# A change to a kernel

A Trainium2 kernel in raw Bass. Each change is traced through the code before it is run; then its result is given, and at the end why.

## The inputs

From the reference program:

~~~python
D_MODEL = 1024
BATCH = 1
SEQ = 256
DEPTH = 1
EPS = 1e-5
NEG_INF = -1e30
A_HEADS = 8
A_HEAD_DIM = 64
A_WIDTH = A_HEADS * A_HEAD_DIM
A_PATTERNS = ((128, 1), (512, 4), (2048, 16))
A_QBLOCK = 64
B_HEADS = 8
B_NOPE = 64
B_ROPE = 32
B_V = 64
B_WIDTH = B_HEADS * B_V
Q_LORA = 256
KV_LORA = 128
ROPE_THETA = 10000.0
B_QBLOCK = 128
OFF_QA = 0
OFF_KA = OFF_QA + A_WIDTH
OFF_VA = OFF_KA + A_WIDTH
OFF_CQ = OFF_VA + A_WIDTH
OFF_CKV = OFF_CQ + Q_LORA
OFF_KR = OFF_CKV + KV_LORA
OFF_GA = OFF_KR + B_ROPE
OFF_GB = OFF_GA + D_MODEL
IN_COLS = OFF_GB + D_MODEL
N_EXPERTS = 32
TOP_K = 4
D_EXPERT = D_MODEL
SWIGLU_LIMIT = 7.0
SWIGLU_ALPHA = 1.702
MOE_BLOCK = 256
kernel_name = "hybrid_dilated_mla_moe_encoder"
_drawn_inputs = setup_inputs
def setup_inputs(seed: int = 0) -> dict:
    key = jax.random.key(seed)
    ks = jax.random.split(key, 20)
    n = jax.random.normal
    f = jnp.float32
    return {
        "x": n(ks[0], (BATCH, SEQ, D_MODEL), f),
        "norm1_g": 1.0 + 0.02 * n(ks[1], (DEPTH, D_MODEL), f),
        "w_in": n(ks[2], (DEPTH, D_MODEL, IN_COLS), f) * D_MODEL ** -0.5,
        "q_a_norm_g": 1.0 + 0.02 * n(ks[3], (DEPTH, Q_LORA), f),
        "kv_a_norm_g": 1.0 + 0.02 * n(ks[4], (DEPTH, KV_LORA), f),
        "w_uq": n(ks[5], (DEPTH, Q_LORA, B_HEADS, B_NOPE + B_ROPE), f) * Q_LORA ** -0.5,
        "w_uk": n(ks[6], (DEPTH, KV_LORA, B_HEADS, B_NOPE), f) * KV_LORA ** -0.5,
        "w_uv": n(ks[7], (DEPTH, KV_LORA, B_HEADS, B_V), f) * KV_LORA ** -0.5,
        "w_a_out": n(ks[8], (DEPTH, A_WIDTH, D_MODEL), f) * A_WIDTH ** -0.5,
        "w_b_out": n(ks[9], (DEPTH, B_WIDTH, D_MODEL), f) * B_WIDTH ** -0.5,
        "w_o": n(ks[10], (DEPTH, D_MODEL, D_MODEL), f) * D_MODEL ** -0.5,
        "norm2_g": 1.0 + 0.02 * n(ks[11], (DEPTH, D_MODEL), f),
        "w_router": n(ks[12], (DEPTH, D_MODEL, N_EXPERTS), f) * D_MODEL ** -0.5,
        "b_router": 0.01 * n(ks[13], (DEPTH, N_EXPERTS), f),
        "w_gate_up": n(ks[14], (DEPTH, N_EXPERTS, D_MODEL, 2 * D_EXPERT), f) * D_MODEL ** -0.5,
        "b_gate_up": 0.02 * n(ks[15], (DEPTH, N_EXPERTS, 2 * D_EXPERT), f),
        "w_down": n(ks[16], (DEPTH, N_EXPERTS, D_EXPERT, D_MODEL), f) * D_EXPERT ** -0.5,
        "b_down": 0.02 * n(ks[17], (DEPTH, N_EXPERTS, D_MODEL), f),
        "final_g": 1.0 + 0.02 * n(ks[18], (D_MODEL,), f),
    }
def setup_inputs(seed=0):
    import zlib
    import numpy as np
    out = dict(_drawn_inputs(seed))
    spreads = {}
    factors = {'q_a_norm_g': 8.0,
     'kv_a_norm_g': 5.21,
     'b_gate_up': 5.153,
     'b_down': 24.136,
     'final_g': 24.584,
     'norm2_g': 3.252,
     'b_router': 4.075}
    for name, (base, spread) in spreads.items():
        noise = np.random.default_rng([zlib.crc32(name.encode()), seed]).standard_normal(out[name].shape)
        drawn = base * np.exp(spread * noise) if base else spread * noise
        out[name] = __import__('jax').numpy.asarray(drawn.astype(out[name].dtype))
    for name, factor in factors.items():
        out[name] = (out[name] * factor).astype(out[name].dtype)
    return out
~~~

## The kernel

This version passes the check below. Parts that the changes do not touch are left out, as marked.

~~~python
import math
from contextlib import ExitStack
import numpy as np
import concourse.bass as bass
from concourse import mybir
F32 = mybir.dt.float32
I32 = mybir.dt.int32
ALU = mybir.AluOpType
ACT = mybir.ActivationFunctionType
AX_X = mybir.AxisListType.X
P = 128
D = 1024
SEQ = 256
TT = SEQ // P
KT = D // P
# ... lines 16 to 18 left out
AW = HEADS * HD
# ... lines 20 to 23 left out
OFF_LATENT = 3 * AW
OFF_GATES = OFF_LATENT + LATENT
# ... lines 26 to 30 left out
E = 32
TOP = 4
F = D
LIMIT, ALPHA = 7.0, 1.702
CAP = 64
ROUNDS = SEQ // CAP
BANK = 512
SLOT = 2048
RING = 24
LATE = 16
FRONT = [("latent", 2), ("qk", 4), ("v", 2), ("uq", 1), ("uk", 1), ("uv", 1), ("gates", 8), ("out", 4), ("wo", 4)]
FIRST = {}
for _name, _n in FRONT:
    FIRST[_name] = sum(n for _, n in FRONT[:len(FIRST)])
N_FRONT = sum(n for _, n in FRONT)
# ... lines 46 to 54 stand in the diff
    inv = 10000.0 ** (-np.arange(0, ROPE, 2, dtype=np.float32) / ROPE)
    ang = np.arange(SEQ, dtype=np.float32)[:, None] * inv[None, :].astype(np.float32)
    cos, sin = np.cos(ang), np.sin(ang)
    rope_cos = np.concatenate([cos, cos], 1).reshape(TT, P, ROPE).transpose(1, 0, 2).reshape(P, -1)
    rope_sin = np.concatenate([sin, -sin], 1).reshape(TT, P, ROPE).transpose(1, 0, 2).reshape(P, -1)
    slot = np.arange(CAP)
# ... lines 61 to 67 stand in the diff
    log_count = np.where(count > 0, np.log(np.maximum(count, 1)), NEG)
    parts = {"ident": ident, "slots": slots, "fold": fold, "cos": rope_cos, "sin": rope_sin, "before": before,
             "ones": ones, "dist": dist, "log_count": log_count}
    at, place = 0, {}
    for name, a in parts.items():
        place[name] = (at, a.shape[1])
        at += a.shape[1]
    return np.concatenate([a.astype(np.float32) for a in parts.values()], 1), place
# ... lines 76 to 78 left out
def pack_front(w_in, w_uq, w_uk, w_uv, w_a_out, w_b_out, w_o):
    slots = list(rows_of(w_in[:, OFF_LATENT:OFF_GATES], 4)) + list(rows_of(w_in[:, 0:2 * AW], 2))
    slots += list(rows_of(w_in[:, 2 * AW:3 * AW], 4))
    slots += list(rows_of(w_uq.reshape(Q_RANK, -1), 2)) + [w_uk.reshape(KV_RANK, -1), w_uv.reshape(KV_RANK, -1)]
    for g in range(8):
        slots += list(rows_of(w_in[:, OFF_GATES + g * 2 * P:OFF_GATES + (g + 1) * 2 * P], KT))
    for half in range(2):
        for w in (w_a_out, w_b_out):
            slots += list(rows_of(w[:, half * BANK:(half + 1) * BANK], 4))
    slots += list(rows_of(w_o, 2))
    packed = np.zeros((len(slots), P, SLOT), np.float32)
# ... lines 90 to 92 left out
def pack_experts(w_gate_up, w_down):
    ups = w_gate_up.reshape(E, KT // SPAN, SPAN, P, 2 * F).transpose(0, 1, 3, 2, 4).reshape(-1, P, SPAN * SLOT)
    downs = w_down.reshape(E, KT, P, D).transpose(0, 2, 1, 3).reshape(-1, P, SPAN * SLOT)
    return np.ascontiguousarray(ups), np.ascontiguousarray(downs)
def build(nc, x, norm1_g, q_a_norm_g, kv_a_norm_g, norm2_g, w_router, b_router, b_gate_up, b_down, final_g,
          front_slots, up_units, down_units, table, out):
    place = constants()[1]
    table_width = sum(n for _, n in place.values())
    fixed_width, front_width = place["cos"][0], place["dist"][0]
    with ExitStack() as ctx:
        def sb(name, shape, dt=F32):
            return ctx.enter_context(nc.sbuf_tensor(name, shape, dt))
        def sem(name):
            return ctx.enter_context(nc.semaphore(name))
        ring = sb("ring", [P, RING, SLOT])
        work = sb("work", [P, 7040])
        const = sb("const", [P, fixed_width])
        g1 = sb("g1", [P, KT])
        gq = sb("gq", [P, Q_RANK // P])
        gkv = sb("gkv", [P, 1])
        g2_col = sb("g2_col", [P, KT])
        eps = sb("eps", [P, 8])
# ... lines 115 to 121 stand in the diff
        def shaped(v, *shape):
            if len(shape) == 2:
                v = v.rearrange("p (a b) -> p a b", a=shape[0])
# ... lines 125 to 128 left out
        def view(area, at, *shape):
            at += late[area][0] * SLOT
            return shaped(flat[:, at:at + int(np.prod(shape))], *shape)
        def held(at, *shape):
            return shaped(work[:, at:at + int(np.prod(shape))], *shape)
        hT = held(0, KT, SEQ)
        scrap = held(0, TT, D)
# ... lines 136 to 148 left out
        gateT = view("g", 0, 2 * KT, SEQ)
        x2T = view("g", 2048, KT, SEQ)
# ... lines 151 to 154 left out
        log_count = view("p", 1024 + SEQ + P, SEQ + P)
        bias_tables = view("p", 1024, 2 * (SEQ + P))
        kr, kr_b, kr_c = (view("p", 1792 + n * TT * ROPE, TT, ROPE) for n in range(3))
# ... lines 158 to 168 stand in the diff
        expert_row = held(6912, 2, CAP)
        g2 = held(2048, D)
        tables = held(3072, front_width - fixed_width)
        router_w = held(3456, KT, E)
        router_b = held(3712, E)
        part_rows = held(3744, TT, P)
        logits, struck = (held(4000 + n * TT * (E + TOP), TT, E + TOP) for n in range(2))
        best, strike = (held(4144 + n * TT * 8, TT, 8) for n in range(2))
        chosen, expo = (held(4176 + n * TT * E, TT, E) for n in range(2))
        gf = flat[:, PER_EXPERT * SLOT:PER_EXPERT * SLOT + D]
        final = shaped(flat[:, (PER_EXPERT + 1) * SLOT:(PER_EXPERT + 2) * SLOT], TT, D)
        def cst(name):
            a, n = place[name]
            return const[:, a:a + n] if a < fixed_width else tables[:, a - fixed_width:a - fixed_width + n]
        ident = cst("ident")
        cos2 = cst("cos").rearrange("p (t n) -> p t n", t=TT)
        sin2 = cst("sin").rearrange("p (t n) -> p t n", t=TT)
        slots, before, ones, fold = (cst(n) for n in ("slots", "before", "ones", "fold"))
        ps = ctx.enter_context(nc.psum_tensor("ps", [P, 8, BANK], F32))
        GATE, UP, Y, MIX = 4, 5, 6, 7
# ... lines 189 to 193 left out
        loaded = [sem(f"slot_loaded{s}") for s in range(RING)]
        grouped = [sem(f"group_loaded{g}") for g in range(RING // SPAN)]
        freed = sem("ring_freed")
# ... lines 197 to 213 left out
        x2_ready, x2_sq, h2_ready = sem("x2_ready"), sem("x2_squares"), sem("h2_ready")
        x2T_ps, x2T_v, x2T_a = sem("x2T_ps"), sem("x2T_vector"), sem("x2T_scalar")
        router_ready = sem("router_ready")
        part_done, part_ready, logit_done, top_ready, expo_ready = sem("part_done"), sem("part_ready"), sem("logit_done"), sem("top_ready"), sem("expo_ready")
# ... lines 218 to 230 stand in the diff
        fin_sq, fin_ready, s_out = sem("fin_squares"), sem("fin_ready"), sem("stored")
        x_rows = x[0].rearrange("(t p) d -> p t d", p=P)
        out_rows = out[0].rearrange("(t p) d -> p t d", p=P)
        up_rows = up_units.rearrange("s p n -> p s n")
        down_rows = down_units.rearrange("s p n -> p s n")
        front_rows = front_slots.rearrange("s p n -> p s n")
        def slot(n, *shape):
            return shaped(ring[:, n % LATE, 0:int(np.prod(shape))], *shape)
        def front_loads(at):
# ... lines 240 to 245 stand in the diff
            widths = {"latent": 4 * LATENT, "uq": 2 * HEADS * QK_B, "uk": HEADS * NOPE, "uv": HEADS * HD}
            front = []
            for name, count in FRONT:
# ... lines 249 to 251 left out
            for t in range(TT):
                sp.dma_start(xrow[:, t:t + 1, :], x_rows[:, t:t + 1, :]).then_inc(s_x[t], 16)
            with nc.allow_non_contiguous_dma(reason="norm weights as columns, 1k words"):
                sp.dma_start(g1[:, :], norm1_g[0].rearrange("(k p) -> p k", p=P)).then_inc(s_g1, 16)
            for n, (dst, src) in enumerate(front):
                if n >= LATE:
                    sp.wait_ge(freed, n - LATE + 1)
                sp.dma_start(dst, src).then_inc(loaded[n % LATE], 16)
# ... lines 260 to 267 stand in the diff
            def after_front(ats):
                for at in ats:
                    sp.wait_ge(freed, max(range(at, N_FRONT, LATE)) + 1)
                    expert_load(0, at)
            after_front(range(11, 16))
            after_front(range(0, 2))
            sp.wait_ge(s_done, 2 * HEADS)
            for at in (16, 17):
                expert_load(0, at)
            after_front(range(2, 3))
            sp.wait_ge(pv_done, HEADS)
            for at in (18, 19):
                expert_load(0, at)
            after_front(range(3, 7))
            sp.wait_ge(ab_done, KT)
            expert_load(0, 20)
            after_front(range(7, 11))
            expert_load(0, 21)
            sp.wait_ge(part_done, TT)
            expert_load(0, 22)
            sp.wait_ge(opened, 1)
            expert_load(0, 23)
# ... lines 290 to 303 stand in the diff
            sp.wait_ge(over_ready, 1)
            any_over = sp.value_load(over[0:1, ROUNDS * E:ROUNDS * E + 1])
            with sp.If(any_over > 0):
                done = sp.alloc_register("over_done_sp")
                sp.reg_mov(done, 0)
                with sp.Fori(1, ROUNDS) as r:
                    with sp.Fori(0, E) as e:
                        need = sp.value_load(over[0:1, bass.ds(r * E + e, 1)])
                        with sp.If(need > 0):
                            k = sp.snap(done)
                            row, low = sp.snap(e * (UP_SLOTS // SPAN)), sp.snap(e * (DOWN_SLOTS // SPAN))
                            sp.reg_add(done, done, 1)
                            sp.wait_ge(scattered, k + 1)
                            for j in range(UP_SLOTS // SPAN):
                                sp.dma_start(ring[:, SPAN * j:SPAN * (j + 1), :], up_rows[:, bass.ds(row + j, 1), :]).then_inc(v_loaded, 16)
                            for j in range(DOWN_SLOTS // SPAN):
                                at = UP_SLOTS + SPAN * j
                                sp.dma_start(ring[:, at:at + SPAN, :], down_rows[:, bass.ds(low + j, 1), :]).then_inc(v_loaded, 16)
                        sp.nop()
                sp.nop()
            sp.nop()
        @block.gpsimd
        def _(pool):
# ... lines 327 to 336 left out
            def turn(rows, a, b, heads):
                nonlocal steps
                half = ROPE // 2
                if heads:
                    c, s = (t.unsqueeze(2).to_broadcast([P, TT, HEADS, ROPE]) for t in (cos2, sin2))
                else:
                    c, s = cos2, sin2
                pool.tensor_tensor(a, rows, c, ALU.mult).then_inc(pool_step, 1)
                pool.tensor_tensor(b, rows, s, ALU.mult).then_inc(pool_step, 1)
                steps += 2
                pool.wait_ge(pool_step, steps)
                if heads:
                    pool.tensor_tensor(rows[:, :, :, 0:half], a[:, :, :, 0:half], b[:, :, :, half:ROPE], ALU.add)
                    return pool.tensor_tensor(rows[:, :, :, half:ROPE], a[:, :, :, half:ROPE], b[:, :, :, 0:half], ALU.add)
                pool.tensor_tensor(rows[:, :, 0:half], a[:, :, 0:half], b[:, :, half:ROPE], ALU.add)
                return pool.tensor_tensor(rows[:, :, half:ROPE], a[:, :, half:ROPE], b[:, :, 0:half], ALU.add)
            pool.wait_ge(s_const, 32)
            pool.wait_ge(kr_ready, 1)
            turn(kr, kr_c, kr_b, False).then_inc(pool_step, 1)
# ... lines 356 to 367 left out
            turn(qb.rearrange("p t (h e) -> p t h e", h=HEADS)[:, :, :, NOPE:QK_B], rope_a, rope_b, True).then_inc(roped, 1)
            pool.wait_ge(pv_done, HEADS)
            pool.memset(y_e, 0.0).then_inc(cleared, 1)
            pool.memset(routing[:, :, :], 0.0).then_inc(moe_zero, 1)
            pool.memset(logits[:, :, E:E + TOP], BIG).then_inc(moe_zero, 1)
            pool.memset(strike[:, :, TOP:8], BIG).then_inc(moe_zero, 1)
# ... lines 374 to 380 left out
        def _(act):
# ... lines 382 to 403 left out
            for t in range(TT):
                act.wait_ge(freed, through("latent"))
# ... lines 406 to 408 left out
            act.wait_ge(freed, through("qk"))
# ... lines 410 to 420 left out
            def take_probsT(k):
                act.wait_ge(pT_ps, k + 1)
                act.activation(probsT[:, k % 2], ps[:, 2 + k % 2, :].rearrange("p (a b) -> p a b", a=TT), ACT.Copy).then_inc(pT_ready, 1)
            exps(0)
            exps(1)
            act.wait_ge(freed, through("v"))
# ... lines 427 to 429 left out
            for p in range(HEADS // 2):
# ... lines 431 to 435 left out
                if p < 2:
                    act.wait_ge(*((uq_half, 1), (freed, through("uq")))[p])
                    act.activation(qb[:, p, 0:5 * QK_B], ps[:, 6, 0:5 * QK_B], ACT.Copy)
                    act.activation(qb[:, p, 5 * QK_B:], ps[:, 7, 0:3 * QK_B], ACT.Copy).then_inc(qb_ready, 1)
                else:
                    act.wait_ge(freed, through(("uk", "uv")[p - 2]))
# ... lines 442 to 447 left out
            for p in range(HEADS // 2):
                act.wait_ge(bT_ps, 2 * p + 1)
                act.activation(qTb[0:QK_B, 2 * p:2 * p + 2, :], ps[0:QK_B, 4 + (2 * p + 2) % 4, :].rearrange("p (a b) -> p a b", a=2),
                               ACT.Copy).then_inc(bq_ready, 1)
# ... lines 452 to 459 left out
            for q in range(4):
                act.dma_start(up_bias[q * E:(q + 1) * E, :], b_gate_up[0][:, q * BANK:(q + 1) * BANK]).then_inc(s_bias, 16)
            act.dma_start(g2, norm2_g[0:1, :].to_broadcast([P, D])).then_inc(s_bias, 16)
            act.wait_ge(cleared, 2)
            for n in range(2):
                act.dma_start(y_e[n * CAP:n * CAP + E, :], b_down[0][:, n * BANK:(n + 1) * BANK]).then_inc(down_bias_in, 16)
            for n in range(4):
                act.wait_ge(gz_ready, 8)
                act.activation(gateT[:, n:2 * KT:4, :], gateT[:, n:2 * KT:4, :], ACT.Sigmoid).then_inc(gates_on, 1)
            for t in range(TT):
                for n in range(2):
                    act.wait_ge(x2_ready, 2 * t + n + 1)
                    act.activation(scrap[:, t, n * BANK:(n + 1) * BANK], xrow[:, t, n * BANK:(n + 1) * BANK], ACT.Square, scale=D ** -0.5,
                                   accum_out=sums[:, 4 + 2 * t + n:5 + 2 * t + n]).then_inc(x2_sq, 1)
                act.wait_ge(x2T_ps, 2 * t + 2)
                act.activation(x2T[:, 4:8, t * P:(t + 1) * P], ps[:, 2 * t + 1, :].rearrange("p (a b) -> p a b", a=4), ACT.Copy).then_inc(x2T_a, 1)
            act.wait_ge(zeroed, 1)
            act.activation(warm[:, 0:1], eps[:, 0:1], ACT.Exp)
            for t in range(TT):
                act.wait_ge(top_ready, t + 1)
# ... lines 480 to 495 stand in the diff
                    act.wait_ge(gT_done, e + 1)
# ... lines 497 to 511 stand in the diff
                done = act.alloc_register("over_done_act")
                act.reg_mov(done, 0)
                with act.Fori(1, ROUNDS) as r:
                    with act.Fori(0, E) as e:
                        need = act.value_load(over[0:1, bass.ds(r * E + e, 1)])
# ... lines 517 to 525 stand in the diff
                            act.activation(sig, gate_c, ACT.Sigmoid, scale=ALPHA).then_inc(v_sig, 1)
                            act.wait_ge(v_yd, k + 1)
                            act.activation(y_e, ps[:, Y, :], ACT.Copy).then_inc(v_y, 1)
# ... lines 529 to 532 left out
            for t in range(TT):
                for n in range(2):
                    act.wait_ge(*((first_banks, 1), (first_banks, 2), (first_banks, 3), (scattered, 1))[2 * t + n])
                    act.activation(h2[:, t, n * BANK:(n + 1) * BANK], ps[:, 2 * t + n, :], ACT.Square, scale=D ** -0.5,
                                   accum_out=sums[:, 4 + 2 * t + n:5 + 2 * t + n]).then_inc(fin_sq, 1)
            for m in range(2 * TT):
                t, a = m // 2, m % 2 * BANK
                act.wait_ge(fin_ready, m + 1)
                act.dma_start(out_rows[:, t:t + 1, a:a + BANK], final[:, t:t + 1, a:a + BANK]).then_inc(s_out, 16)
            act.wait_ge(s_out, 16 * 2 * TT)
        @block.vector
        def _(dve):
# ... lines 545 to 576 left out
            dve.wait_ge(freed, through("qk"))
# ... lines 578 to 588 left out
            def maxes(k):
                dve.wait_ge(s_done, k + 1)
                b = k % 2
                if k < HEADS:
                    dve.wait_ge(biased, k + 1)
                    for t in range(TT):
                        at = P * (TT - 1 - t)
# ... lines 596 to 612 left out
            def take_gates(g):
                dve.wait_ge(freed, FIRST["gates"] + g + 1)
# ... lines 615 to 633 left out
            dve.tensor_tensor(router_w, router_w, g2_col[:, :].unsqueeze(2).to_broadcast([P, KT, E]), ALU.mult).then_inc(router_ready, 1)
# ... lines 635 to 643 left out
            for d in range(KT):
# ... lines 645 to 649 left out
                dve.tensor_tensor(gateT[:, d, :], gateT[:, d, :], gateT[:, KT + d, :], ALU.add).then_inc(merged, 1)
# ... lines 651 to 655 left out
            def residual(t, n):
                dve.wait_ge(*((wo_done, 1), (wo_done, 1), (wo_done, 2), (freed, through("wo")))[2 * t + n])
# ... lines 658 to 665 left out
            def choose(t):
# ... lines 667 to 676 left out
                dve.tensor_scalar(sums[:, 12 + t:13 + t], best[:, t, 0:1], -1.0, None, ALU.mult).then_inc(top_ready, 1)
# ... lines 678 to 680 left out
                dve.tensor_scalar(chosen[:, t, :], struck[:, t, 0:E], -BIG, None, ALU.is_equal).then_inc(chosen_ready, 1)
            def normed(t, n):
                a = n * BANK
                dve.scalar_tensor_tensor(out=h2[:, t, a:a + BANK], in0=xrow[:, t, a:a + BANK], scalar=sums[:, 2 + t:3 + t], in1=g2[:, a:a + BANK],
                                         op0=ALU.mult, op1=ALU.mult).then_inc(h2_ready, 1)
# ... lines 686 to 702 left out
            stepped(dve.scalar_tensor_tensor(out=struck[:, :, 0:E], in0=counts[:, 0:TT * E].rearrange("p (t e) -> p t e", t=TT),
                                             scalar=1.0, in1=chosen[:, :, :], op0=ALU.add, op1=ALU.mult))
            step_wait()
            def build_places(r):
# ... lines 707 to 713 stand in the diff
                    dve.tensor_scalar(gated[:, b, t, :].rearrange("p (n s) -> p n s", n=2), slots.unsqueeze(1).to_broadcast([P, 2, CAP]), places[:, t, bass.ds(je, 1)], routing[:, t, bass.ds(e, 1)],
                                      ALU.is_equal, ALU.mult)
                return dve.tensor_copy(expert_row[:, b, :], fold[:, bass.ds(e, 1)].to_broadcast([P, CAP]))
            def clamp_gate():
                return dve.tensor_scalar(gate_c, ps[:, GATE, :], LIMIT, None, ALU.min)
            def clamp_up():
# ... lines 720 to 728 stand in the diff
                stepped(dve.tensor_scalar(over[0:1, r * E:(r + 1) * E], counts[0:1, TT * E:(TT + 1) * E], float(CAP * r), None, ALU.is_gt))
# ... lines 730 to 735 stand in the diff
            stepped(dve.tensor_reduce(sums[:, 4:6], expo[:, :, :], AX_X, ALU.add))
            step_wait()
            stepped(dve.reciprocal(sums[:, 6:8], sums[:, 4:6]))
            step_wait()
            for t in range(TT):
                last = dve.tensor_scalar(routing[:, t, 0:E], expo[:, t, :], sums[:, 6 + t:7 + t], None, ALU.mult)
# ... lines 742 to 744 left out
            for n in range(2):
                a = n * CAP
                last = dve.tensor_copy(gated[:, 1, :, a:a + E], routing[:, :, 0:E])
            last.then_inc(first_gates, 1)
            build_gated(0, 0, 0).then_inc(gated_ready, 1)
            dve.wait_ge(first_ps, 1)
            build_gated(1, 1, 1).then_inc(gated_ready, 1)
# ... lines 752 to 757 stand in the diff
                    clamp_gate().then_inc(clamped, 1)
                    dve.wait_ge(clamped, e + 1)
                    dve.wait_ge(clamped2, e + 1)
                    dve.scalar_tensor_tensor(out=up_c, in0=up_c, scalar=1.0, in1=gate_c, op0=ALU.add, op1=ALU.mult).then_inc(raised, 1)
                    dve.wait_ge(raised, e + 1)
                    dve.wait_ge(sig_ready, e + 1)
# ... lines 764 to 770 stand in the diff
            with dve.If(any_over > 0):
                dve.wait_ge(scattered, 1)
                done = dve.alloc_register("over_done_dve")
                dve.reg_mov(done, 0)
                with dve.Fori(1, ROUNDS) as r:
                    with dve.Fori(0, E) as e:
                        need = dve.value_load(over[0:1, bass.ds(r * E + e, 1)])
                        with dve.If(need > 0):
                            k = dve.snap(done)
                            build_picks(0, r * E + e)
                            build_gated(0, e, r * E + e).then_inc(v_pick, 1)
                            dve.wait_ge(v_up, k + 1)
# ... lines 783 to 787 left out
                            dve.scalar_tensor_tensor(out=up_c, in0=up_c, scalar=1.0, in1=gate_c, op0=ALU.add, op1=ALU.mult).then_inc(v_raised, 1)
                            dve.wait_ge(v_raised, k + 1)
                            dve.wait_ge(v_sig, k + 1)
                            dve.tensor_tensor(act_v, up_c, sig, ALU.mult).then_inc(v_act, 1)
                            dve.wait_ge(v_aTd, k + 1)
                            dve.tensor_copy(actT, ps[:, MIX, :]).then_inc(v_aT, 1)
# ... lines 794 to 797 left out
            def last_norm(t, n):
                dve.wait_ge(power, 6 + t)
                dve.scalar_tensor_tensor(out=final[:, t, n * BANK:(n + 1) * BANK], in0=ps[:, 2 * t + n, :], scalar=sums[:, 2 + t:3 + t],
                                         in1=gf[:, n * BANK:(n + 1) * BANK], op0=ALU.mult, op1=ALU.mult).then_inc(fin_ready, 1)
# ... lines 802 to 811 left out
        def _(pe):
            def arrived(n):
                pe.wait_ge(loaded[n % LATE], 16 * (n // LATE + 1))
# ... lines 815 to 821 left out
            for k in range(KT):
# ... lines 823 to 829 left out
                if k == 3:
                    last.then_inc(freed, 1)
            last.then_inc(freed, 1)
            for k in range(KT):
# ... lines 834 to 839 left out
                if k % 2:
                    last.then_inc(freed, 1)
# ... lines 842 to 874 left out
            for k in range(KT):
# ... lines 876 to 885 left out
                if k % 4 == 3:
                    last.then_inc(freed, 1)
            def latent_part(n):
# ... lines 889 to 891 left out
                if n < 2:
# ... lines 893 to 896 left out
                    last.then_inc((uq_half, freed)[n], 1)
# ... lines 898 to 900 left out
                last.then_inc(freed, 1)
# ... lines 902 to 924 left out
            def gates(g):
# ... lines 926 to 933 left out
                last.then_inc(freed, 1)
# ... lines 935 to 960 left out
            mix_out(3, 0).then_inc(freed, 1)
# ... lines 962 to 967 left out
            for d in range(4, KT):
                pe.wait_ge(merged, d - 3)
                last = mix_out(d, 0)
                if d in (4, 7):
                    last.then_inc(freed, 1)
# ... lines 973 to 986 left out
            def add_parts(t):
                pe.wait_ge(part_ready, t + 1)
                pe.matmul(ps[:, 5, t * E:(t + 1) * E], part_rows[:, t, :], fold[:, 0:E], start=True, stop=True).then_inc(logit_done, 1)
# ... lines 990 to 995 left out
            for k in range(KT):
# ... lines 997 to 1001 left out
                if k == 0:
                    last.then_inc(freed, 1)
# ... lines 1004 to 1016 left out
            for k in range(KT):
                last = project(1, k, 1)
                if k % 2:
                    last.then_inc(freed, 1)
# ... lines 1021 to 1026 left out
            counts = ps[:, GATE, P:P + (TT + 1) * E]
            pe.wait_ge(chosen_ready, 1)
            add_parts(1)
            pe.matmul(counts[:, 0:E], before, chosen[:, 0, :], start=True, stop=True, skip_group_check=True)
            pe.matmul(counts[:, 2 * E:3 * E], ones, chosen[:, 0, :], start=True, stop=False, skip_group_check=True)
            pe.matmul(counts[:, E:2 * E], ones, chosen[:, 0, :], start=False, stop=False, skip_group_check=True)
            open_sums(0, 1)
            pe.wait_ge(chosen_ready, 2)
# ... lines 1035 to 1047 stand in the diff
                    last = pe.transpose(ps[:, bank, c * P:(c + 1) * P], rows[:, c * P:(c + 1) * P], ident)
                return last
            def turn_gated(b, bank=MIX):
                for t in range(TT):
                    last = pe.transpose(ps[:, bank, t * P:(t + 1) * P], gated[:, b, t, :], ident)
                return last
            def lhs(rows, k):
                a = k % 4 * P + k // 4 * CAP
# ... lines 1056 to 1065 stand in the diff
                return last
            def up_biases(b):
                for bank, n in ((GATE, 0), (UP, 1), (GATE, 1), (UP, 0)):
                    rows = slice(E * (2 * (bank - GATE) + n), E * (2 * (bank - GATE) + n + 1))
                    pe.matmul(ps[n * CAP:(n + 1) * CAP, bank, :], expert_row[rows, b, :], up_bias[rows, :], start=False, stop=False,
                              skip_group_check=True)
            def down_tile(k, w):
                for n in range(2):
                    last = pe.matmul(ps[n * CAP:(n + 1) * CAP, Y, :], lhs(actT, k), w[:, n * BANK:(n + 1) * BANK],
                                     start=k == 0, stop=k == KT - 1, skip_group_check=True)
                return last
            def scatter(b, n):
                t, half = divmod(n, 2)
# ... lines 1079 to 1131 stand in the diff
            pe.wait_ge(over_ready, 1)
            any_over = pe.value_load(over[0:1, ROUNDS * E:ROUNDS * E + 1])
            with pe.If(any_over > 0):
                done = pe.alloc_register("over_done_pe")
                pe.reg_mov(done, 0)
                with pe.Fori(1, ROUNDS) as r:
                    with pe.Fori(0, E) as e:
                        need = pe.value_load(over[0:1, bass.ds(r * E + e, 1)])
# ... lines 1140 to 1153 stand in the diff
                            pe.wait_ge(v_gT, k + 1)
                            pe.wait_ge(v_act, k + 1)
                            turn(act_v).then_inc(v_aTd, 1)
                            pe.wait_ge(v_aT, k + 1)
                            for j in range(KT):
                                last = down_tile(j, slot(UP_SLOTS + j // 2, 2, D)[:, j % 2, :])
# ... lines 1160 to 1170 left out
def kernel(**inputs):
# ... lines 1172 to 1174 left out
    given = {name: np.ascontiguousarray(inputs[name]) for name in INPUTS}
# ... lines 1176 to 1185 left out
~~~

## The check

Each version is built for the chip and then run in the instruction-level simulator with its race detector on. The run must end, and the outputs must be finite and agree with the reference within bounds. A version can fail by a data race, a semaphore race, a deadlock, NaN or inf, wrong values, a read of memory that it has not written, or a refusal by the build. The simulator fills memory that was never written with NaN and refuses most reads of bytes that still belong to an earlier tile.

## Change 1, to the kernel above

~~~diff
--- before.py
+++ after.py
@@ -46,9 +46,10 @@
 UP_SLOTS = KT
 DOWN_SLOTS = KT // 2
 PER_EXPERT = UP_SLOTS + DOWN_SLOTS
-UNROLL = RING // PER_EXPERT
+PAIR = RING // PER_EXPERT
 SPAN = 4
-TURNS = E // UNROLL
+TURNS = E // PAIR
+UNROLL = 2 * PAIR
 def constants():
     p = np.arange(P)
     ident = np.eye(P)
@@ -61,7 +62,7 @@
     slots = np.tile(slot, (P, 1))
     before = (p[:, None] < p[None, :]).astype(np.float32)
     ones = np.ones((P, P))
-    fold = np.tile(np.concatenate([np.eye(E), np.zeros((E, UNROLL))], 1), (P // E, 1))
+    fold = np.tile(np.concatenate([np.eye(E), np.zeros((E, PAIR))], 1), (P // E, 1))
     delta = p[:, None] - (np.arange(SEQ + P)[None, :] - P)
     dist = np.abs(delta)
     count = sum(((delta % d == 0) & (dist <= w // 2)).astype(int) for w, d in PATTERNS)
@@ -115,7 +116,7 @@
         sums = sb("sums", [P, 16])
         warm = sb("warm", [P, 2])
         soft = sb("soft", [P, 2, 8])
-        routing = sb("routing", [P, TT, E + UNROLL])
+        routing = sb("routing", [P, TT, E + PAIR])
         places = sb("places", [P, TT, ROUNDS * E])
         over = sb("over", [1, ROUNDS * E + 1], I32)
         late = {"a": (16, 0), "s": (18, 0), "p": (19, 0), "o": (20, 0), "g": (21, 0), "x": (23, 0)}
@@ -158,11 +159,11 @@
         oT = view("o", 0, HEADS, SEQ)
         bias_a = view("o", 1024, 2, SEQ + P)
         h2 = held(0, TT, D)
-        x_e = held(2048, BANK)
-        xT_e = held(2560, BANK)
+        xT = held(2048, 4, 4, CAP)
+        xT_over = held(2048, KT, CAP)
         gate_c, up_c, sig, y_e = (held(3072 + n * BANK, BANK) for n in range(4))
         actT, act_v = gate_c, up_c
-        pick = held(5120, 2, TT, CAP)
+        pick = held(5120, TT, 2 * CAP)
         gated = held(5376, 2, TT, P)
         gatedT = held(5888, 2, TT, P)
         up_bias = held(6400, BANK)
@@ -218,13 +219,13 @@
         chosen_ready, rout_ready, count_done = sem("chosen_ready"), sem("rout_ready"), sem("count_done")
         first_gates, first_ps, down_bias_in = sem("first_gates"), sem("first_ps"), sem("down_bias_loaded")
         over_ready, moe_zero = sem("over_ready"), sem("moe_zero")
-        pick_ready, gated_ready, gathered, xe_ready, xT_done, xT_ready = (sem(n) for n in ("pick_ready", "gated_ready", "gathered", "xe_ready", "xT_done", "xT_ready"))
+        pick_ready, gated_ready, gathered, gathered_low, xT_ready, xT_high = (sem(n) for n in ("pick_ready", "gated_ready", "gathered", "gathered_low", "xT_ready", "xT_high"))
         gT_done, gT_ready, up_done, clamped, sig_ready = (sem(n) for n in ("gatedT_done", "gatedT_ready", "up_done", "clamped", "sig_ready"))
         act_ready, actT_done, actT_ready, y_ready = (sem(n) for n in ("act_ready", "actT_done", "actT_ready", "y_ready"))
         first_banks = sem("first_banks_done")
         clamped2, raised, scattered = sem("clamped_up"), sem("raised"), sem("scattered")
-        v_loaded, v_pick, v_gathered, v_xe, v_xTd, v_xT, v_gTd, v_gT = (sem("over_" + n) for n in (
-            "loaded", "pick", "gathered", "xe", "xT_done", "xT", "gatedT_done", "gatedT"))
+        v_loaded, v_pick, v_gathered, v_xT, v_gTd, v_gT = (sem("over_" + n) for n in (
+            "loaded", "pick", "gathered", "xT", "gatedT_done", "gatedT"))
         v_up, v_cl, v_sig, v_act, v_aTd, v_aT, v_yd, v_y = (sem("over_" + n) for n in (
             "up_done", "clamped", "sig", "act", "actT_done", "actT", "y_done", "y"))
         v_gate, v_cl2, v_raised = sem("over_gate_done"), sem("over_clamped_up"), sem("over_raised")
@@ -240,6 +241,12 @@
             return len(range(at, N_FRONT, LATE)) if at < LATE else 0
         def through(name):
             return FIRST[name] + dict(FRONT)[name]
+        def homes(pair, high):
+            if pair % 2:
+                return xT[:, 2:4] if high else xT[:, 0:2]
+            return xT[:, 1:4:2] if high else xT[:, 0:3:2]
+        def fine(turn, at):
+            return turn in (0, 1, TURNS - 1)
         block = ctx.enter_context(nc.Block())
         @block.sync
         def _(sp):
@@ -260,8 +267,8 @@
             def unit(i, g):
                 u, j = divmod(g, PER_EXPERT // SPAN)
                 if j < UP_SLOTS // SPAN:
-                    return up_rows[:, bass.ds(i * (UNROLL * UP_SLOTS // SPAN) + (u * UP_SLOTS // SPAN + j), 1), :]
-                return down_rows[:, bass.ds(i * (UNROLL * DOWN_SLOTS // SPAN) + (u * DOWN_SLOTS // SPAN + j - UP_SLOTS // SPAN), 1), :]
+                    return up_rows[:, bass.ds(i * (PAIR * UP_SLOTS // SPAN) + (u * UP_SLOTS // SPAN + j), 1), :]
+                return down_rows[:, bass.ds(i * (PAIR * DOWN_SLOTS // SPAN) + (u * DOWN_SLOTS // SPAN + j - UP_SLOTS // SPAN), 1), :]
             def expert_load(i, at):
                 g, part = divmod(at, SPAN)
                 sp.dma_start(ring[:, at:at + 1, :], unit(i, g)[:, :, part * SLOT:(part + 1) * SLOT]).then_inc(loaded[at], 16)
@@ -290,14 +297,16 @@
             def group_load(i, g):
                 sp.wait_ge(freed, i * RING + (N_FRONT - RING + SPAN * (g + 1)))
                 sp.dma_start(ring[:, SPAN * g:SPAN * (g + 1), :], unit(i, g)).then_inc(grouped[g], 16)
-            with sp.Fori(1, TURNS - 1) as i:
+            def fine_load(i, at):
+                sp.wait_ge(freed, i * RING + (N_FRONT - RING + at + 1))
+                expert_load(i, at)
+            for at in range(RING):
+                fine_load(1, at)
+            with sp.Fori(2, TURNS - 1) as i:
                 for g in range(RING // SPAN):
                     group_load(i, g)
-            for g in range(RING // SPAN - 1):
-                group_load(TURNS - 1, g)
-            for at in range(RING - SPAN, RING):
-                sp.wait_ge(freed, (TURNS - 1) * RING + (N_FRONT - RING + at + 1))
-                expert_load(TURNS - 1, at)
+            for at in range(RING):
+                fine_load(TURNS - 1, at)
             sp.wait_ge(freed, N_FRONT + (TURNS - 1) * RING + PER_EXPERT + 1)
             sp.dma_start(gf, final_g.rearrange("(a d) -> a d", a=1).to_broadcast([P, D])).then_inc(s_gf, 16)
             sp.wait_ge(freed, N_FRONT + E * PER_EXPERT)
@@ -480,16 +489,15 @@
                 last = act.activation(expo[:, t, :], logits[:, t, 0:E], ACT.Exp, bias=sums[:, 12 + t:13 + t])
             last.then_inc(expo_ready, 1)
             act.activation(warm[:, 1:2], eps[:, 0:1], ACT.Sigmoid)
-            def take(dst, bank=MIX):
-                return act.activation(dst, ps[:, bank, :], ACT.Copy)
             def take_gatedT(b, bank=MIX):
                 return act.activation(gatedT[:, b].rearrange("p a b -> p (a b)"), ps[:, bank, 0:TT * P], ACT.Copy)
-            act.wait_ge(gathered, 1)
-            take(x_e).then_inc(xe_ready, 1)
-            act.wait_ge(xT_done, 1)
-            take(xT_e).then_inc(xT_ready, 1)
+            def take_xT(pair, high, bank=UP):
+                return act.activation(homes(pair, high).rearrange("p u k s -> p k u s"),
+                                      ps[:, bank, :].rearrange("p (k u s) -> p k u s", k=4, u=2), ACT.Copy)
+            act.wait_ge(gathered_low, 1)
+            take_xT(0, 0, MIX).then_inc(xT_ready, 1)
             act.wait_ge(first_ps, 1)
-            take_gatedT(1, Y).then_inc(y_ready, 1)
+            take_gatedT(1).then_inc(y_ready, 1)
             def experts(i):
                 for u in range(UNROLL):
                     e = i * UNROLL + u
@@ -497,15 +505,14 @@
                     take_gatedT(u % 2).then_inc(gT_ready, 1)
                     act.wait_ge(clamped, e + 1)
                     act.activation(sig, gate_c, ACT.Sigmoid, scale=ALPHA).then_inc(sig_ready, 1)
-                    act.wait_ge(gathered, e + 2)
-                    take(x_e, Y).then_inc(xe_ready, 1)
-                    act.wait_ge(xT_done, e + 2)
-                    take(xT_e, UP).then_inc(xT_ready, 1)
+                    if not (isinstance(i, int) and e >= E - PAIR):
+                        act.wait_ge(gathered, e + 2)
+                        take_xT(u // PAIR + 1, u % PAIR).then_inc(xT_ready, 1)
                     act.wait_ge(freed, i * (UNROLL * PER_EXPERT) + (N_FRONT + (u + 1) * PER_EXPERT))
                     act.activation(y_e, ps[:, Y, :], ACT.Copy).then_inc(y_ready, 1)
-            experts(0)
-            with act.Fori(1, E // UNROLL) as i:
+            with act.Fori(0, E // UNROLL - 1) as i:
                 experts(i)
+            experts(E // UNROLL - 1)
             act.wait_ge(over_ready, 1)
             any_over = act.value_load(over[0:1, ROUNDS * E:ROUNDS * E + 1])
             with act.If(any_over > 0):
@@ -517,9 +524,7 @@
                         with act.If(need > 0):
                             k = act.snap(done)
                             act.wait_ge(v_gathered, k + 1)
-                            take(x_e).then_inc(v_xe, 1)
-                            act.wait_ge(v_xTd, k + 1)
-                            take(xT_e).then_inc(v_xT, 1)
+                            act.activation(xT_over, ps[:, MIX, :].rearrange("p (k s) -> p k s", k=KT), ACT.Copy).then_inc(v_xT, 1)
                             act.wait_ge(v_gTd, k + 1)
                             take_gatedT(0).then_inc(v_gT, 1)
                             act.wait_ge(v_cl, k + 1)
@@ -707,7 +712,7 @@
                 return dve.tensor_scalar(places[:, :, r * E:(r + 1) * E], struck[:, :, 0:E], -float(1 + CAP * r), None, ALU.add)
             def build_picks(b, je):
                 for t in range(TT):
-                    last = dve.tensor_scalar(pick[:, b, t, :], slots, places[:, t, bass.ds(je, 1)], None, ALU.is_equal)
+                    last = dve.tensor_scalar(pick[:, t, b * CAP:(b + 1) * CAP], slots, places[:, t, bass.ds(je, 1)], None, ALU.is_equal)
                 return last
             def build_gated(b, e, je):
                 for t in range(TT):
@@ -720,9 +725,9 @@
                 return dve.tensor_scalar(up_c, ps[:, UP, :], LIMIT, -LIMIT, ALU.min, ALU.max)
             stepped(build_places(0))
             step_wait()
-            build_picks(0, 0).then_inc(pick_ready, 1)
+            build_picks(0, 0)
+            build_picks(1, 1).then_inc(pick_ready, 1)
             normed(1, 1)
-            build_picks(1, 1).then_inc(pick_ready, 1)
             for r in range(1, ROUNDS):
                 stepped(build_places(r))
             for r in range(ROUNDS):
@@ -730,6 +735,8 @@
             stepped(dve.tensor_reduce(sums[0:1, 14:15], counts[0:1, TT * E:(TT + 1) * E], AX_X, ALU.max))
             step_wait()
             dve.tensor_scalar(over[0:1, ROUNDS * E:ROUNDS * E + 1], sums[0:1, 14:15], float(CAP), None, ALU.is_gt).then_inc(over_ready, 1)
+            dve.wait_ge(gathered, 1)
+            dve.tensor_copy(homes(0, 1).rearrange("p u k s -> p k u s"), ps[:, Y, :].rearrange("p (k u s) -> p k u s", k=4, u=2)).then_inc(xT_high, 1)
             dve.wait_ge(expo_ready, 1)
             stepped(dve.tensor_tensor(expo[:, :, :], expo[:, :, :], chosen[:, :, :], ALU.mult))
             step_wait()
@@ -752,6 +759,10 @@
             with dve.Fori(0, E // UNROLL) as i:
                 for u in range(UNROLL):
                     e = i * UNROLL + u
+                    if u % PAIR == 0:
+                        dve.wait_ge(gathered, e + 1)
+                        build_picks(0, e + PAIR)
+                        build_picks(1, e + PAIR + 1).then_inc(pick_ready, 1)
                     dve.wait_ge(up_done, e + 1)
                     clamp_up().then_inc(clamped2, 1)
                     dve.wait_ge(freed, i * (UNROLL * PER_EXPERT) + (N_FRONT + u * PER_EXPERT + UP_SLOTS))
@@ -764,7 +775,6 @@
                     dve.tensor_tensor(act_v, up_c, sig, ALU.mult).then_inc(act_ready, 1)
                     dve.wait_ge(actT_done, e + 1)
                     dve.tensor_copy(actT, ps[:, MIX, :]).then_inc(actT_ready, 1)
-                    build_picks(u % 2, e + 2).then_inc(pick_ready, 1)
                     build_gated(u % 2, e + 2, e + 2).then_inc(gated_ready, 1)
             dve.wait_ge(over_ready, 1)
             any_over = dve.value_load(over[0:1, ROUNDS * E:ROUNDS * E + 1])
@@ -1035,13 +1045,26 @@
             pe.matmul(counts[:, E:2 * E], before, chosen[:, 1, :], start=False, stop=True, skip_group_check=True)
             pe.matmul(counts[:, 2 * E:3 * E], ones, chosen[:, 1, :], start=False, stop=True, skip_group_check=True).then_inc(count_done, 1)
             open_sums(1, 0)
-            def gather(b, bank=MIX, first=False):
+            def picked(bank, q, k, t, first, last):
+                return pe.matmul(ps[:, bank, q * 2 * CAP:(q + 1) * 2 * CAP], h2[:, t, k * P:(k + 1) * P], pick[:, t, :], start=first, stop=last,
+                                 skip_group_check=True)
+            def gather_first():
                 for t in range(TT):
-                    if first:
-                        pe.wait_ge(h2_ready, 2 * t + 2)
-                    for n in range(2):
-                        last = pe.matmul(ps[n * CAP:(n + 1) * CAP, bank, :], pick[:, b, t, :], h2[:, t, n * BANK:(n + 1) * BANK],
-                                         start=t == 0, stop=t == TT - 1)
+                    for k in range(KT):
+                        if k % 4 == 0:
+                            pe.wait_ge(h2_ready, 2 * t + k // 4 + 1)
+                        last = picked((MIX, Y)[k // 4], k % 4, k, t, t == 0 and k % 4 == 0, t == TT - 1)
+                        if t == TT - 1 and k == 3:
+                            last.then_inc(gathered_low, 1)
+                last.then_inc(gathered, 1)
+            def gather(k):
+                for t in range(TT):
+                    last = picked(UP, k % 4, k, t, t == 0, t == TT - 1)
+                return last
+            def gather_over():
+                for k in range(KT):
+                    for t in range(TT):
+                        last = pe.matmul(ps[:, MIX, k * CAP:(k + 1) * CAP], h2[:, t, k * P:(k + 1) * P], pick[:, t, 0:CAP], start=t == 0, stop=t == TT - 1)
                 return last
             def turn(rows, bank=MIX):
                 for c in range(4):
@@ -1056,10 +1079,10 @@
                 return rows[:, a:a + CAP]
             def halves(at):
                 return ring[:, at, 0:F], ring[:, at, F:2 * F]
-            def up_tile(b, k, w, up_sem):
+            def up_tile(x, k, w, up_sem):
                 for bank in (UP, GATE):
                     for n in range(2):
-                        last = pe.matmul(ps[n * CAP:(n + 1) * CAP, bank, :], lhs(xT_e, k), w[bank - GATE][:, n * BANK:(n + 1) * BANK],
+                        last = pe.matmul(ps[n * CAP:(n + 1) * CAP, bank, :], x, w[bank - GATE][:, n * BANK:(n + 1) * BANK],
                                          start=k == 0, stop=k == KT - 1, skip_group_check=True)
                     if bank == UP and k == KT - 1:
                         last.then_inc(up_sem, 1)
@@ -1079,53 +1102,66 @@
                 rows = slice(half * CAP, (half + 1) * CAP)
                 return pe.matmul(ps[:, n, :], gatedT[rows, b, t, :], y_e[rows, :], start=False, stop=False, skip_group_check=True)
             pe.wait_ge(pick_ready, 1)
-            gather(0, first=True).then_inc(gathered, 1)
+            gather_first()
             open_sums(1, 1).then_inc(opened, 1)
-            pe.wait_ge(xe_ready, 1)
-            turn(x_e).then_inc(xT_done, 1)
-            pe.wait_ge(first_gates, 1)
-            turn_gated(1, Y).then_inc(first_ps, 1)
             pe.wait_ge(over_ready, 1)
             pe.wait_ge(down_bias_in, 32)
             pe.wait_ge(xT_ready, 1)
             def experts(i):
+                static = isinstance(i, int)
                 for u in range(UNROLL):
                     e = i * UNROLL + u
                     b = u % 2
+                    pair = u // PAIR
                     def use(j):
-                        at = u * PER_EXPERT + j
-                        if isinstance(i, int) and (i == 0 or at >= RING - SPAN):
-                            pe.wait_ge(loaded[at], 16 * (front_loads(at) + 1 + (i > 0)))
+                        at = u % PAIR * PER_EXPERT + j
+                        turn = i * (UNROLL // PAIR) + pair
+                        if static and fine(turn, at):
+                            pe.wait_ge(loaded[at], 16 * (front_loads(at) + sum(fine(n, at) for n in range(turn + 1))))
                         elif at % SPAN == 0:
-                            pe.wait_ge(grouped[at // SPAN], i * 16)
+                            pe.wait_ge(grouped[at // SPAN], i * (16 * UNROLL // PAIR) + 16 * (pair - 1))
                         return halves(at)
                     for k in range(KT):
-                        up_tile(b, k, use(k), up_done).then_inc(freed, 1)
+                        if static and e == 0 and k == 4:
+                            pe.wait_ge(xT_high, 1)
+                        up_tile(homes(pair, k // 4)[:, b, k % 4, :], k, use(k), up_done).then_inc(freed, 1)
+                        if static and e == 0 and k == 1:
+                            pe.wait_ge(first_gates, 1)
+                            turn_gated(1).then_inc(first_ps, 1)
                         if k == 5:
                             pe.wait_ge(gated_ready, e + 1)
+                            if static and e == 0:
+                                pe.wait_ge(y_ready, 1)
                             turn_gated(b).then_inc(gT_done, 1)
                         if k == 6:
                             up_biases(b)
+                    following = not (static and e >= E - PAIR)
                     pe.wait_ge(y_ready, e + 1)
                     for n in range(2 * TT):
                         scatter(1 - b, n)
-                    pe.wait_ge(pick_ready, e + 2)
-                    gather(1 - b, Y).then_inc(gathered, 1)
+                    if following:
+                        if b == 0:
+                            pe.wait_ge(pick_ready, i * (UNROLL // PAIR) + (pair + 2))
+                        pe.wait_ge(clamped2, e + 1)
+                        gather(4 * b)
                     pe.wait_ge(gT_ready, e + 1)
                     pe.wait_ge(act_ready, e + 1)
                     turn(act_v).then_inc(actT_done, 1)
-                    pe.wait_ge(xe_ready, e + 2)
-                    turn(x_e, UP).then_inc(xT_done, 1)
+                    if following:
+                        for k in range(4 * b + 1, 4 * b + 4):
+                            last = gather(k)
+                        last.then_inc(gathered, 1)
                     pe.wait_ge(actT_ready, e + 1)
                     for j in range(DOWN_SLOTS):
                         w = use(UP_SLOTS + j)
                         down_tile(2 * j, w[0])
                         down_tile(2 * j + 1, w[1]).then_inc(freed, 1)
-                    pe.wait_ge(xT_ready, e + 2)
+                    if following:
+                        pe.wait_ge(xT_ready, e + 2)
             experts(0)
-            with pe.Fori(1, TURNS - 1) as i:
+            with pe.Fori(1, E // UNROLL - 1) as i:
                 experts(i)
-            experts(TURNS - 1)
+            experts(E // UNROLL - 1)
             pe.wait_ge(y_ready, E + 1)
             for n in range(2 * TT):
                 scatter((E - 1) % 2, n).then_inc(first_banks if n < 3 else scattered, 1)
@@ -1140,14 +1176,12 @@
                         with pe.If(need > 0):
                             k = pe.snap(done)
                             pe.wait_ge(v_pick, k + 1)
-                            gather(0).then_inc(v_gathered, 1)
-                            pe.wait_ge(v_xe, k + 1)
-                            turn(x_e).then_inc(v_xTd, 1)
+                            gather_over().then_inc(v_gathered, 1)
                             pe.wait_ge(v_xT, k + 1)
                             turn_gated(0).then_inc(v_gTd, 1)
                             pe.wait_ge(v_loaded, k * (16 * PER_EXPERT // SPAN) + 16 * PER_EXPERT // SPAN)
                             for j in range(KT):
-                                last = up_tile(0, j, halves(j), v_up)
+                                last = up_tile(xT_over[:, j, :], j, halves(j), v_up)
                                 if j == 0:
                                     up_biases(0)
                             last.then_inc(v_gate, 1)
~~~

### Trace

1. Hunks, in order.
- Constants: PAIR = 24 // 12 = 2, TURNS = 16, UNROLL = 4. `fold` and `routing` keep their widths.
- Buffers: `x_e`/`xT_e` become `xT` (2048..3071) and `xT_over` (2048..2559). `pick` becomes [P, TT, 128], still 256 words.
- Semaphores: `xe_ready` and `xT_done` go, `gathered_low` and `xT_high` come, and two overflow ones go.
- `homes` and `fine` are new.
- Sync: turns 1 and 15 load slot by slot, turns 2..14 by group.
- Scalar: `take_xT` from MIX once, then from UP. `take_gatedT(1)` now reads MIX. The last two experts gather nothing.
- Vector: both picks are built under one `pick_ready`, a copy Y -> xT gives `xT_high`, and picks are built once per pair.
- Tensor: gathers produce transposed rows directly (MIX/Y first, then UP). `up_tile` takes its operand. Wait counts are rewritten. The overflow path uses `gather_over`.

2. Ring counts. Is a load count off? `experts(0)` covers turns 0 and 1, Fori(1, 7) covers turns 2..13, and `experts(7)` covers turns 14 and 15. Turn 0 waits for front_loads + 1, turn 1 for front_loads + 2, turn 15 for front_loads + 3; the sync engine issues exactly those slot loads. Turn 2 waits for grouped 1*32 + 16*(0-1) = 16. Turn 14 waits for 7*32 - 16 = 208 = 13*16, and turns 2..14 are 13 group loads. `fine_load(1, 0)` waits for freed 24 + 3 + 1 = 28, which is N_FRONT (27) plus the first slot freed. The counts agree.

3. Picks. Expert 0: the vector engine waits for gathered 1, builds picks 2 and 3, and pick_ready becomes 2; the tensor engine waits for i*2 + pair + 2 = 2. Expert 2: the vector engine waits for gathered 3, which is given after expert 1's gather, so both gathers of the pair have read `pick`; pick_ready becomes 3 and the wait is 3. Expert 4 (i=1): the wait is 4 and the count 1 + 2 + 1 = 4. Expert 30: the vector engine waits for gathered 31 = 1 + 30, and gathers for experts 0..29 supply it. It builds columns 32 and 33 of `places`, inside 128 and written by `build_places(1)`. No hang here.

4. Homes. Even pair: expert b=0 reads blocks 0 and 1, b=1 reads blocks 2 and 3. During expert 0 the scalar engine writes `homes(1, 0)` = blocks 0 and 1; during expert 1 `homes(1, 1)` = blocks 2 and 3. Odd pair: b=0 reads blocks 0 and 2, then `homes(2, 0)` rewrites blocks 0 and 2; b=1 reads 1 and 3, then they are rewritten. Each rewrite waits for gathered e+2, which follows the up tiles of expert e in the tensor queue, and matmuls complete in program order. In the steady state no live block is overwritten. For e=29, gathered is 31 and the scalar wait is 31; experts 30 and 31 skip on both sides.

5. PSUM of the steady gather. Does it destroy UP? `pe.wait_ge(clamped2, e + 1)` precedes `gather(4 * b)`, so clamp_up has read the bank. Each k uses start at t=0 and finishes at t=1 before the next k starts; the Trainium skill's page on PSUM says start clears bits over the bank, not data, so the finished quarters keep their values. The next up tiles into UP wait for xT_ready e+2, after the scalar read. Closed.

6. PSUM of the first gather. MIX and Y each get start only on the first matmul (t=0, k=0 or 4); the other quarters find cleared bits and overwrite, and t=1 accumulates. MIX is reused by `turn_gated(1)` after xT_ready 1, and again at k=5 after y_ready 1. Y is read by the vector copy before xT_high, and `down_tile` comes later in the tensor queue than the xT_high wait. No bank is shared unordered.

7. Start-up deadlock? The tensor engine waits for h2_ready 4, supplied by `normed(1, 1)` after pick_ready. The vector engine then waits for gathered 1, given by `gather_first` before the tensor engine waits for over_ready. first_gates, first_ps and y_ready follow without a cycle.

8. New bytes of `xT`. What lived at 2048..3071 before? `g2 = held(2048, D)` occupies exactly 2048..3071, and `normed(t, n)` reads `in1=g2[:, a:a + BANK]` with a = n*512. So `normed(1, 1)` reads words 2560..3071. `xT` block q spans 2048 + 256q.. for 256 words: block 0 is 2048..2303, block 1 2304..2559, block 2 2560..2815, block 3 2816..3071.

9. Who writes there first? `act.wait_ge(gathered_low, 1)` then `take_xT(0, 0, MIX)` writes `xT[:, 0:3:2]`, blocks 0 and 2. Block 2 (2560..2815) lies inside the half that `normed(1, 1)` reads.

10. Is that read ordered before the write? In `gather_first` the waits are `2 * t + k // 4 + 1`: 1 at t=0 k=0, 2 at t=0 k=4, 3 at t=1 k=0, 4 at t=1 k=4. `if t == TT - 1 and k == 3: last.then_inc(gathered_low, 1)` fires after the wait for 3 and before the wait for 4. The vector order is `build_picks(1, 1).then_inc(pick_ready, 1)` and then `normed(1, 1)`. That instruction is the fourth h2_ready increment, as the per-half waits presuppose; the calls for the other three are left out. Thus gathered_low needs pick_ready and three h2_ready increments, all before `normed(1, 1)`.

11. Could another wait of the scalar engine close it? Its preceding printed waits are zeroed and top_ready; expo then follows, and none of these depends on `normed(1, 1)`. The tensor wait for over_ready, which would cover it, comes after gathered_low. In the replaced code the scalar engine waited for `gathered`, given after the old `first=True` wait for h2_ready 4, so its write over g2 was ordered. The narrower signal dropped that edge. Nothing orders a scalar write of 2560..2815 after the vector read of the same bytes.

12. The vector copy into `homes(0, 1)`, blocks 1 and 3, stands behind `gathered` 1 and thus behind h2_ready 4, so it is ordered. The overflow path: `xT_over` is written after v_gathered and read after v_xT; `gather_over` fills 8*64 = 512 columns of one bank, each quadrant-wide group finished before the next start.

13. Weighing. Counts, banks and homes close. The first low-half take overlaps the tail of g2 with no edge, on every run of the program, independent of data. In time, twelve fp32 matmuls may well outlast one 512-element vector operation, so values would probably stay right; a detector that goes by ordering should still report the pair. The forecast is a data race between `take_xT(0, 0, MIX)` and `normed(1, 1)` on words 2560..2815 of `work`.

Verdict before the run: it fails with a data race (chance of passing: 7 in 100).

### Result

The version failed with a data race.

~~~text
RaceCondition: Single-core race (core 0)
WRITE(work) without proper synchronization with prior op READ(work) which is DVE instruction #197, but this WRITE is only synchronized with DVE instructions through #196.
Prior Instruction I-1124 : DVE TensorScalarPtr out=[dt.float32@work_set+1536:[[7040, 128], [1, 512]]] in=[dt.float32@ring_set+48640:[[49152, 128], [1, 512]], dt.float32@sums_set+3:[[16, 128], [1, 1]], dt.float32@work_set+2560:[[7040, 128], [1, 512]]] op0=AluOpType.mult reverse0=False op1=AluOpType.mult reverse1=False apply_transpose=False is_tensor_scalar_addr=False is_scalar_tensor_tensor=True is_tensor_tensor_scan=False negate_second_output=False  update:S[h2_ready]++1
Current Instruction I-616 : ACT Activation wait:S[gathered_low]>=1 out=[dt.float32@work_set+2048:[[7040, 128], [64, 4], [512, 2], [1, 64]]] in=[dt.float32@ps_set+3584:[[4096, 128], [1, 512]], 0, 1, 0] func=ActivationFunctionType.Copy  update:S[xT_ready]++1
~~~

## Trying a fix

Steps 9 to 11 found this fault. DVE instruction #197 is `normed(1, 1)`, reading words 2560 to 3071 as `g2`; the ACT write, synchronized only through #196, is `take_xT(0, 0, MIX)` behind `gathered_low`. The repair must supply the fourth `h2_ready` count to that write, leaving the early half gather alone.

~~~diff
--- before.py
+++ after.py
@@ -495,4 +495,5 @@
                 return act.activation(homes(pair, high).rearrange("p u k s -> p k u s"),
                                       ps[:, bank, :].rearrange("p (k u s) -> p k u s", k=4, u=2), ACT.Copy)
+            act.wait_ge(h2_ready, 4)
             act.wait_ge(gathered_low, 1)
             take_xT(0, 0, MIX).then_inc(xT_ready, 1)
~~~

The fourth `h2_ready` increment sits on `normed(1, 1)` itself, so the scalar write of blocks 0 and 2 follows the last read of `g2`. That operation comes before the vector engine's own wait for `gathered`, so no cycle arises. The wait counts every increment the code gives, so no stray one can race with it. The remaining risk is a second fault hidden behind the first, in the new PSUM groups or the rewritten counts, which recount cleanly. Chance of passing: 86 in 100.

The patched version passed the check.

The patched version passed the check, which confirms the missing edge and shows no second fault behind it; it was not run on a chip. The patch cures the fault and gives up only the overlap of `take_xT(0, 0, MIX)` with `normed(1, 1)`. A wait for 4 in `gather_first` before `gathered_low` would order the write too, but would also put the tensor engine's matmuls behind that wait (not run). That the wait counts every increment rests on left-out `normed` calls.

## Why change 1 failed

The deciding rule comes from the Trainium skill's overview page: engines run in parallel and only semaphores order them. Before the change, the gather's first form waited for `2 * t + 2`, which is 4 at t=1, before it gave `gathered`. The scalar engine wrote `x_e`, words 2048 to 2559, behind that signal, and `xT_e`, words 2560 to 3071, behind the later `xT_done`, so both reuses of the words of `g2` were ordered.

A chip has the same missing edge. Twelve matmuls follow `pick_ready`, so a late read is likely rare (not run).

The trace in hindsight. The forecast of the trace was right. Steps 8 to 10 decided it, and the patched version, which adds only the missing count, passed. Step 12 is false in "each quadrant-wide group finished": with `h2[:, t, k * P:(k + 1) * P]` as the first operand, each `gather_over` group covers 128 partitions, which is four quadrants, and 64 columns; the groups still do not overlap in time. Steps 10 and 11 rest partly on left-out lines, namely the other `normed` calls and the place of `top_ready`; the message settles that no wait there orders the pair. Step 13's "values would probably stay right" is a guess that no run shows.

To carry over. When a wait on finished work is replaced by a signal given part-way through that work, list the accesses that the old wait also ordered, above all where the consumer writes a buffer that aliases an operand of a producer not yet finished.
